# Rebalancing of DMA queues, start-up constant loads and PSUM pool use around the layer boundaries of the two-layer trunk

A Trainium2 kernel in Tile, reviewed for correctness before it was run.

## The reference

~~~python
import math
import jax, jax.numpy as jnp
from jax import lax
import numpy as np
D_MODEL = 1024
BATCH = 1
SEQ = 1024
DEPTH = 2
N_EVEN = (DEPTH + 1) // 2
N_ODD = DEPTH // 2
D_FF = 4 * D_MODEL
NORM_EPS = 1e-5
SSD_WIDTH = D_MODEL
SSD_HEAD_DIM = 64
SSD_HEADS = SSD_WIDTH // SSD_HEAD_DIM
SSD_GROUPS = 2
SSD_STATE = 128
SSD_CONV = 4
SSD_CHUNK = 128
SSD_XBC = SSD_WIDTH + 2 * SSD_GROUPS * SSD_STATE
SSD_IN = SSD_WIDTH + SSD_XBC + SSD_HEADS
GMLP_WIDTH = D_MODEL
GMLP_GROUPS = 8
GMLP_GROUP_DIM = GMLP_WIDTH // GMLP_GROUPS
GMLP_CHUNK = 128
EVEN_IN = SSD_IN + 2 * GMLP_WIDTH
EVEN_MIX = SSD_WIDTH + GMLP_WIDTH
CONF_WIDTH = D_MODEL
CONF_KERNEL = 31
HGRN_HEADS = 8
HGRN_EXPAND = 128
HGRN_HEAD_V = D_MODEL // HGRN_HEADS
HGRN_K = HGRN_HEADS * HGRN_EXPAND
HGRN_V = HGRN_HEADS * HGRN_HEAD_V
HGRN_CHUNK = 64
ODD_IN = 2 * CONF_WIDTH + 2 * HGRN_K + 2 * HGRN_V
ODD_MIX = CONF_WIDTH + HGRN_V
kernel_name = "hybrid_ssd_gmlp_conformer_hgrn2_trunk"
def rmsnorm(x, g):
    xf = x.astype(jnp.float32)
    y = xf * lax.rsqrt(jnp.mean(xf * xf, axis=-1, keepdims=True) + NORM_EPS)
    return (y * g).astype(x.dtype)
def layernorm(x, g, b):
    xf = x.astype(jnp.float32)
    mu = jnp.mean(xf, axis=-1, keepdims=True)
    var = jnp.mean(jnp.square(xf - mu), axis=-1, keepdims=True)
    return ((xf - mu) * lax.rsqrt(var + NORM_EPS) * g + b).astype(x.dtype)
def causal_depthwise_conv(x, w, b):
    width = w.shape[0]
    xp = jnp.pad(x, ((0, 0), (width - 1, 0), (0, 0)))
    y = lax.conv_general_dilated(xp, w[:, None, :].astype(x.dtype), window_strides=(1,), padding="VALID",
                                 dimension_numbers=("NWC", "WIO", "NWC"), feature_group_count=x.shape[-1])
    return y + b
def ssd_mixer(proj, conv_w, conv_b, dt_bias, a_log, d_skip, norm_g):
    bsz, seqlen, _ = proj.shape
    nc, q = seqlen // SSD_CHUNK, SSD_CHUNK
    g, hpg, p, n = SSD_GROUPS, SSD_HEADS // SSD_GROUPS, SSD_HEAD_DIM, SSD_STATE
    z, xbc, dt = jnp.split(proj, [SSD_WIDTH, SSD_WIDTH + SSD_XBC], axis=-1)
    xbc = jax.nn.silu(causal_depthwise_conv(xbc, conv_w, conv_b))
    xs, bm, cm = jnp.split(xbc, [SSD_WIDTH, SSD_WIDTH + g * n], axis=-1)
    xs = xs.astype(jnp.float32).reshape(bsz, nc, q, g, hpg, p)
    bm = bm.astype(jnp.float32).reshape(bsz, nc, q, g, n)
    cm = cm.astype(jnp.float32).reshape(bsz, nc, q, g, n)
    dt = jax.nn.softplus(dt.astype(jnp.float32).reshape(bsz, nc, q, g, hpg) + dt_bias.reshape(g, hpg))
    a = -jnp.exp(a_log.astype(jnp.float32)).reshape(g, hpg)
    acs = jnp.cumsum(dt * a, axis=2)
    xdt = xs * dt[..., None]
    causal = jnp.tril(jnp.ones((q, q), dtype=bool))
    seg = acs[:, :, :, None] - acs[:, :, None, :]
    lmat = jnp.exp(jnp.where(causal[:, :, None, None], seg, -jnp.inf))
    cb = jnp.einsum("bclgn,bcsgn->bclsg", cm, bm)
    y_diag = jnp.einsum("bclsgj,bcsgjp->bclgjp", cb[..., None] * lmat, xdt)
    decay_to_end = jnp.exp(acs[:, :, -1:] - acs)
    decay_from_start = jnp.exp(acs)
    chunk_decay = jnp.exp(acs[:, :, -1])
    def step(h, inp):
        b_c, c_c, x_c, dte, dfs, cd = inp
        y_off = jnp.einsum("blgn,bgjpn,blgj->blgjp", c_c, h, dfs)
        h = h * cd[..., None, None] + jnp.einsum("blgn,blgj,blgjp->bgjpn", b_c, dte, x_c)
        return h, y_off
    h0 = jnp.zeros((bsz, g, hpg, p, n), jnp.float32)
    sw = lambda t: jnp.moveaxis(t, 1, 0)
    _, y_off = lax.scan(step, h0, (sw(bm), sw(cm), sw(xdt), sw(decay_to_end), sw(decay_from_start), sw(chunk_decay)))
    y = y_diag + jnp.moveaxis(y_off, 0, 1) + d_skip.astype(jnp.float32).reshape(g, hpg)[:, :, None] * xs
    y = y.reshape(bsz, seqlen, SSD_WIDTH) * jax.nn.silu(z.astype(jnp.float32))
    yg = y.reshape(bsz, seqlen, g, SSD_WIDTH // g)
    yg = yg * lax.rsqrt(jnp.mean(yg * yg, axis=-1, keepdims=True) + NORM_EPS)
    return (yg.reshape(bsz, seqlen, SSD_WIDTH) * norm_g).astype(proj.dtype)
def gmlp_mixer(proj, ln_g, ln_b, w_s, b_s):
    bsz, seqlen, _ = proj.shape
    nc, q = seqlen // GMLP_CHUNK, GMLP_CHUNK
    u, v = jnp.split(jax.nn.gelu(proj, approximate=False), 2, axis=-1)
    v = layernorm(v, ln_g, ln_b).reshape(bsz, nc, q, GMLP_GROUPS, GMLP_GROUP_DIM)
    causal = jnp.tril(jnp.ones((q, q), dtype=bool))
    w = jnp.where(causal[None], w_s, 0.0)
    mixed = jnp.einsum("gts,bcsgd->bctgd", w, v) + jnp.transpose(b_s)[:, :, None]
    return (u * mixed.reshape(bsz, seqlen, GMLP_WIDTH)).astype(proj.dtype)
def conformer_conv_mixer(proj, conv_w, conv_b, ln_g, ln_b):
    a, gate = jnp.split(proj, 2, axis=-1)
    h = a * jax.nn.sigmoid(gate)
    h = causal_depthwise_conv(h, conv_w, conv_b)
    return jax.nn.silu(layernorm(h, ln_g, ln_b)).astype(proj.dtype)
def hgrn2_mixer(proj, lower_bound, norm_g):
    bsz, seqlen, _ = proj.shape
    nc, c, h, dk, dv = seqlen // HGRN_CHUNK, HGRN_CHUNK, HGRN_HEADS, HGRN_EXPAND, HGRN_HEAD_V
    qx, fx, ix, gx = jnp.split(proj, [HGRN_K, 2 * HGRN_K, 2 * HGRN_K + HGRN_V], axis=-1)
    fx = fx.astype(jnp.float32).reshape(bsz, nc, c, h, dk)
    lb = lower_bound.reshape(h, dk)
    log_f = jnp.logaddexp(jnp.log(lb), jnp.log1p(-lb) + jax.nn.log_sigmoid(fx))
    k = (1.0 - lb) * jax.nn.sigmoid(-fx)
    qv = qx.astype(jnp.float32).reshape(bsz, nc, c, h, dk) * (dk ** -0.5)
    iv = ix.astype(jnp.float32).reshape(bsz, nc, c, h, dv)
    bcum = jnp.cumsum(log_f, axis=2)
    mid = bcum[:, :, c // 2:c // 2 + 1]
    qg = qv * jnp.exp(bcum - mid)
    kg = k * jnp.exp(mid - bcum)
    causal = jnp.tril(jnp.ones((c, c), dtype=bool))
    att = jnp.where(causal, jnp.einsum("bnthk,bnshk->bnhts", qg, kg), 0.0)
    o_intra = jnp.einsum("bnhts,bnshv->bnthv", att, iv)
    q_dec = qv * jnp.exp(bcum)
    k_dec = k * jnp.exp(bcum[:, :, -1:] - bcum)
    chunk_decay = jnp.exp(bcum[:, :, -1])
    def step(s, inp):
        qd, kd, vc, cd = inp
        o = jnp.einsum("blhk,bhkv->blhv", qd, s)
        s = s * cd[..., None] + jnp.einsum("blhk,blhv->bhkv", kd, vc)
        return s, o
    s0 = jnp.zeros((bsz, h, dk, dv), jnp.float32)
    sw = lambda t: jnp.moveaxis(t, 1, 0)
    _, o_inter = lax.scan(step, s0, (sw(q_dec), sw(k_dec), sw(iv), sw(chunk_decay)))
    o = (o_intra + jnp.moveaxis(o_inter, 0, 1)).reshape(bsz, seqlen, h, dv)
    o = o * lax.rsqrt(jnp.mean(o * o, axis=-1, keepdims=True) + NORM_EPS) * norm_g.reshape(h, dv)
    o = o.reshape(bsz, seqlen, HGRN_V) * jax.nn.silu(gx.astype(jnp.float32))
    return o.astype(proj.dtype)
def setup_inputs(seed: int = 0) -> dict:
    key = jax.random.key(seed)
    ks = iter(jax.random.split(key, 32))
    nrm = lambda shape, scale: jax.random.normal(next(ks), shape, jnp.float32) * scale
    gain = lambda shape: 1.0 + nrm(shape, 0.02)
    dt0 = jnp.exp(jax.random.uniform(next(ks), (N_EVEN, SSD_HEADS), jnp.float32, math.log(1e-3), math.log(1e-1)))
    return {
        "x": nrm((BATCH, SEQ, D_MODEL), 1.0),
        "even_w_in": nrm((N_EVEN, D_MODEL, EVEN_IN), D_MODEL ** -0.5),
        "even_w_out": nrm((N_EVEN, EVEN_MIX, D_MODEL), EVEN_MIX ** -0.5),
        "ssd_conv_w": nrm((N_EVEN, SSD_CONV, SSD_XBC), SSD_CONV ** -0.5),
        "ssd_conv_b": nrm((N_EVEN, SSD_XBC), 0.02),
        "ssd_dt_bias": dt0 + jnp.log(-jnp.expm1(-dt0)),
        "ssd_a_log": jnp.log(jax.random.uniform(next(ks), (N_EVEN, SSD_HEADS), jnp.float32, 1.0, 16.0)),
        "ssd_d": gain((N_EVEN, SSD_HEADS)),
        "ssd_norm_g": gain((N_EVEN, SSD_WIDTH)),
        "gmlp_ln_g": gain((N_EVEN, GMLP_WIDTH)),
        "gmlp_ln_b": nrm((N_EVEN, GMLP_WIDTH), 0.02),
        "gmlp_w_s": nrm((N_EVEN, GMLP_GROUPS, GMLP_CHUNK, GMLP_CHUNK), GMLP_CHUNK ** -0.5),
        "gmlp_b_s": gain((N_EVEN, GMLP_GROUPS, GMLP_CHUNK)),
        "odd_w_in": nrm((N_ODD, D_MODEL, ODD_IN), D_MODEL ** -0.5),
        "odd_w_out": nrm((N_ODD, ODD_MIX, D_MODEL), ODD_MIX ** -0.5),
        "conf_conv_w": nrm((N_ODD, CONF_KERNEL, CONF_WIDTH), CONF_KERNEL ** -0.5),
        "conf_conv_b": nrm((N_ODD, CONF_WIDTH), 0.02),
        "conf_ln_g": gain((N_ODD, CONF_WIDTH)),
        "conf_ln_b": nrm((N_ODD, CONF_WIDTH), 0.02),
        "hgrn_lb_logits": nrm((N_ODD, HGRN_K), 0.1),
        "hgrn_norm_g": gain((N_ODD, HGRN_V)),
        "mix_norm_g": gain((DEPTH, D_MODEL)),
        "ffn_norm_g": gain((DEPTH, D_MODEL)),
        "ffn_w1": nrm((DEPTH, D_MODEL, D_FF), D_MODEL ** -0.5),
        "ffn_w2": nrm((DEPTH, D_FF, D_MODEL), D_FF ** -0.5),
        "final_norm_g": gain((D_MODEL,)),
    }
def reference(x, even_w_in, even_w_out, ssd_conv_w, ssd_conv_b, ssd_dt_bias, ssd_a_log, ssd_d, ssd_norm_g,
              gmlp_ln_g, gmlp_ln_b, gmlp_w_s, gmlp_b_s, odd_w_in, odd_w_out, conf_conv_w, conf_conv_b,
              conf_ln_g, conf_ln_b, hgrn_lb_logits, hgrn_norm_g, mix_norm_g, ffn_norm_g, ffn_w1, ffn_w2,
              final_norm_g):
    lb_all = jnp.cumsum(jax.nn.softmax(hgrn_lb_logits.astype(jnp.float32), axis=0), axis=0)
    lb_all = lb_all - lb_all[:1]
    for layer in range(DEPTH):
        h = rmsnorm(x, mix_norm_g[layer])
        if layer % 2 == 0:
            e = layer // 2
            proj = h @ even_w_in[e]
            ssd_y = ssd_mixer(proj[..., :SSD_IN], ssd_conv_w[e], ssd_conv_b[e], ssd_dt_bias[e],
                              ssd_a_log[e], ssd_d[e], ssd_norm_g[e])
            gmlp_y = gmlp_mixer(proj[..., SSD_IN:], gmlp_ln_g[e], gmlp_ln_b[e], gmlp_w_s[e], gmlp_b_s[e])
            y = jnp.concatenate([ssd_y, gmlp_y], axis=-1) @ even_w_out[e]
        else:
            o = layer // 2
            proj = h @ odd_w_in[o]
            conf_y = conformer_conv_mixer(proj[..., :2 * CONF_WIDTH], conf_conv_w[o], conf_conv_b[o],
                                          conf_ln_g[o], conf_ln_b[o])
            hgrn_y = hgrn2_mixer(proj[..., 2 * CONF_WIDTH:], lb_all[o], hgrn_norm_g[o])
            y = jnp.concatenate([conf_y, hgrn_y], axis=-1) @ odd_w_out[o]
        x = x + y
        h = rmsnorm(x, ffn_norm_g[layer])
        x = x + jnp.square(jax.nn.relu(h @ ffn_w1[layer])) @ ffn_w2[layer]
    return rmsnorm(x, final_norm_g)
_first_inputs = setup_inputs
def setup_inputs(seed=0):
    import zlib
    import numpy as np
    out = dict(_first_inputs(seed))
    spreads = {}
    factors = {'ssd_conv_b': 3.106,
     'ssd_d': 6.889,
     'ssd_norm_g': 4.572,
     'gmlp_ln_g': 8.0,
     'gmlp_ln_b': 8.0,
     'gmlp_b_s': 6.787,
     'conf_conv_b': 6.217,
     'conf_ln_g': 8.0,
     'conf_ln_b': 8.0,
     'hgrn_norm_g': 8.0,
     'final_norm_g': 2.798}
    for name, (base, spread) in spreads.items():
        noise = np.random.default_rng([zlib.crc32(name.encode()), seed]).standard_normal(out[name].shape)
        drawn = base * np.exp(spread * noise) if base else spread * noise
        out[name] = __import__('jax').numpy.asarray(drawn.astype(out[name].dtype))
    for name, factor in factors.items():
        out[name] = (out[name] * factor).astype(out[name].dtype)
    return out
_narrow_inputs = setup_inputs
def setup_inputs(seed=0):
    out = dict(_narrow_inputs(seed))
    wider = {'ssd_d': 4.39,
     'ssd_norm_g': 3.85,
     'gmlp_ln_g': 4.77,
     'gmlp_ln_b': 5.1,
     'gmlp_b_s': 3.87,
     'conf_ln_g': 6.04,
     'conf_ln_b': 6.07,
     'hgrn_norm_g': 7.33,
     'ffn_norm_g': 7.71,
     'final_norm_g': 3.16}
    for name, times in wider.items():
        mean = out[name].mean()
        out[name] = (mean + times * (out[name] - mean)).astype(out[name].dtype)
    return out
_drawn_inputs = setup_inputs
def setup_inputs(seed=0):
    import zlib
    import numpy as np
    out = dict(_drawn_inputs(seed))
    spreads = {}
    factors = {}
    for name, (base, spread) in spreads.items():
        noise = np.random.default_rng([zlib.crc32(name.encode()), seed]).standard_normal(out[name].shape)
        drawn = base * np.exp(spread * noise) if base else spread * noise
        out[name] = __import__('jax').numpy.asarray(drawn.astype(out[name].dtype))
    for name, factor in factors.items():
        out[name] = (out[name] * factor).astype(out[name].dtype)
    return out
~~~

## The kernel before

This version passed the check below.

Parts that the change does not touch are left out, as marked.

~~~python
from collections import deque
import concourse.bass as bass
import concourse.tile as tile
from concourse import mybir
F32 = mybir.dt.float32
F32R = mybir.dt.float32r
BF16 = mybir.dt.bfloat16
U32 = mybir.dt.uint32
AF = mybir.ActivationFunctionType
ALU = mybir.AluOpType
PSUM = bass.MemoryType.PSUM
DRAM = bass.MemoryType.DRAM
P = 128
D = 1024
T = 1024
HALF = 512
NT = 8
EPS = 1e-5
FF = 4096
WB = 1040
VEC = [
    ("mixg0", 8), ("mixg1", 8), ("ffng0", 8), ("ffng1", 8), ("fing", 8),
# ... lines 23 to 25 left out
VOFF, NV = {}, 0
# ... lines 27 to 31 left out
HP = 500
SEGW = (slice(0, 512), slice(512, 768), slice(768, 1024))
SEGS = tuple(slice(i, i + 256) for i in range(0, 1024, 256))
# ... lines 35 to 40 left out
class Trunk:
# ... lines 42 to 55 left out
    def slot(self, name="s"):
        return self.sp.tile([P, 1024], F32, tag="s", name=self.nm(name))
    def mm_ps(self):
        return self.psA.tile([P, HALF], F32, tag="mm", name=self.nm("mm"))
    def sm_ps(self):
        return self.psB.tile([P, HALF], F32, tag="sm", name=self.nm("sm"))
    def small(self, shape, tag, bufs=2, dt=F32):
        if shape == [P, 256]:
            return self.kp.tile(shape, F32, tag="h2", bufs=self.nh2, name=self.nm(tag))
        if shape == [P, HALF] or shape[1:] == [4, P]:
            sq = tag == "sq"
            t = self.kp.tile([P, HALF], F32, tag=tag if sq else "hs", bufs=self.nsq if sq else self.nhs, name=self.nm(tag))
            return t if len(shape) == 2 else t.rearrange("p (a b) -> p a b", b=P)
        if shape == [P, P]:
            return self.kp.tile(shape, F32, tag="qs", bufs=14, name=self.nm(tag))
        return self.kp.tile(shape, dt, tag=tag, bufs=bufs, name=self.nm(tag))
# ... lines 72 to 77 left out
    def wop(self, name):
        return self.wp.tile([P, WB], F32, tag="wo", bufs=2 * self.nwh, name=self.nm(name))
    def wraw(self, src):
        t = self.wp.tile([P, WB], F32, tag="wr", bufs=self.nwr, name=self.nm("wr"))
# ... lines 82 to 169 left out
    def norm_tile(self, st, r, rs, i):
# ... lines 171 to 180 left out
        else:
            nc.sync.dma_start(self.out[i][:, r], lo)
    def norm_fin(self, st, r):
        rs = self.norm_fac(st, r)
        for i in range(NT):
# ... lines 186 to 226 left out
    def acts(self, st):
        return list(zip(st["hi"], st["lo"]))
    def out_chunk(self, wsrc, acts, X, norm=None, fill=0, segs=(hs(0), hs(1))):
        nc = self.nc
        wino = norm is not None and "ops" in norm
# ... lines 232 to 261 left out
    def combine(self, w):
        n = w.shape[0]
        s = [self.dp.tile([n, P, T], F32, name=self.nm("ws")) for _ in range(4)]
# ... lines 265 to 271 left out
    def background(self, ap, n):
        if not self.bg:
            return
        t = self.kp.tile([P, 1], F32, tag="gate", bufs=1, name=self.nm("gate"))
# ... lines 276 to 280 left out
    def ffn_in(self, l, st, hid, load):
        nc, ops, tt = self.nc, st["ops"], self.nc.vector.tensor_tensor
        w1, nhead = self.a["w1"][l], self.nhead
        L, H = slice(0, HALF), slice(HALF, 2 * HALF)
# ... lines 285 to 334 left out
        def square(t, src=None):
            self.last_relu = nc.scalar.activation(t, t if src is None else src, AF.Relu)
            nc.scalar.activation(t, t, AF.Square)
        def put(name, u, src, eng=nc.scalar):
            eng.dma_start(hid[name][u // 2][:, u % 2 * HALF:u % 2 * HALF + HALF], src)
        def neg_sub(o, x, w):
            nc.vector.scalar_tensor_tensor(o, x, -1.0, w, ALU.mult, ALU.subtract)
        def unit(u, ws):
# ... lines 343 to 356 left out
            prod(pa, ws(), "T3", False, True)
            s3 = snap(pa)
            h1 = self.slot("hid")
            tt(h1[:, H], s3, s5, ALU.add)
# ... lines 361 to 366 left out
            tt(h2[:, H], h0[:, L], h0[:, H], ALU.subtract)
            put("N1", u, h2[:, H], nc.gpsimd)
            neg_sub(h2[:, L], h2[:, H], h1[:, H])
            put("N2", u, h2[:, L], nc.gpsimd)
            tt(h0[:, H], h1[:, H], h0[:, H], ALU.subtract)
            put("T3", u, h0[:, H], nc.gpsimd)
            prod(pa, ws(), "T4", False, True)
            square(h1[:, L], pa)
            put("B21", u, h1[:, L])
            neg_sub(h2[:, L], h2[:, L], h1[:, L])
            put("N4", u, h2[:, L], nc.gpsimd)
        units = [unit(u, nextw) for u in range(FF // P // 2)]
        late = lambda *names: [f(name) for name in names for f in st["late"]]
# ... lines 380 to 393 left out
    def ffn(self, l, st, xd, norm_g):
        nc, tt = self.nc, self.nc.vector.tensor_tensor
        w2 = self.a["w2"][l]
        L, H = hs(0), hs(1)
        hid = {n: self.dp.tile([NT, P, T], F32, name=self.nm("hid")) for n in ("B11", "B21", "N2", "N1", "T3", "B22", "N4")}
        ws = self.wsum
        ready = {}
        def hload(name, m):
            t, hh, hl = self.slot("ft"), self.slot("fh"), self.slot("fl")
            nc.gpsimd.dma_start(t, hid[name][m])
            with self.tc.high_priority(HP):
                self.split(t, hh, hl)
# ... lines 406 to 411 left out
        X = [self.slot("x") for _ in range(NT)]
        box = {}
        def prod(ps, w, name, c, first, cols):
            mm = nc.tensor.matmul
            wh, wl = w
            for k in range(8):
                hh, hl = ready[name, c * 4 + k // 2]
                r = slice(k % 2 * HALF + cols.start, k % 2 * HALF + cols.stop)
                cw = slice(k * P, k * P + P)
                st_, sp_ = first and c == 0 and k == 0, (c == 1 or name == "N4") and k == 7
                out = ps[:, cols]
                part = cols.stop - cols.start < HALF
                mm(out, R(wh[:, cw]), R(hh[:, r]), start=st_, stop=part, skip_group_check=not first)
                mm(out, R(wh[:, cw]), R(hl[:, r]), start=False, stop=part, skip_group_check=not first)
                mm(out, R(wl[:, cw]), R(hh[:, r]), start=False, stop=part or sp_, skip_group_check=not first)
        def fin(i, r, ps, sign):
            x = X[i][:, r]
            t = self.small([P, r.stop - r.start], "xr")
            if ps is None:
                nc.sync.dma_start(t, xd[i][:, r])
            with self.tc.high_priority(HP):
                if ps is None:
                    tt(x, x, rs[:, r], ALU.mult)
                    tt(x, t, x, ALU.add if sign > 0 else ALU.subtract)
                else:
                    tt(t, ps, rs[:, r], ALU.mult)
                    tt(x, x, t, ALU.add if sign > 0 else ALU.subtract)
                self.norm_sq(box["norm"], i, r)
        def copy(x, ps):
            with self.tc.high_priority(HP):
                nc.scalar.copy(x, ps)
        def add(x, ps):
            with self.tc.high_priority(HP):
                tt(x, x, ps, ALU.add)
        pa, pc = [None] * 4, [None] * 4
        plan = (("B11", w2[:, 0]), ("B21", w2[:, 1]), ("N2", ws[1]), ("N1", ws[0]), ("T3", ws[2]), ("B22", ws[3]),
                ("N4", w2[:, 3]))
# ... lines 449 to 452 left out
                for m in range(4 * c, 4 * c + 4):
                    if (plan[n][0], m) not in ready:
                        hload(plan[n][0], m)
        ask(0)
        for i, (n, c) in enumerate(order):
            name, wsrc = plan[n]
            ask(i + 1)
            if i == 2:
                box["norm"] = norm_g(X)
            if n == 5 and c == 0:
                for o in range(4, NT):
                    nc.sync.dma_start(X[o][:, L], xd[o][:, L])
            if n == 6 and c == 1:
                w = [self.wload(wsrc[2 * o + c]) for o in range(4)]
                for r in SEGS[:2]:
                    for o in range(4):
                        prod(pa[o], w[o], name, c, False, r)
                        fin(o + 4, r, pa[o][:, r], -1)
                    if r.start == 0:
                        self.norm_fin(box["norm"], r)
                continue
            for o in range(4):
                w = self.wload(wsrc[2 * o + c])
                if c == 0 and n == 0:
                    pa[o] = self.mm_ps()
                elif c == 0 and n in (1, 3):
                    pc[o] = self.sm_ps()
                ps = pc[o] if n in (1, 3, 5) else pa[o]
                prod(ps, w, name, c, n in (0, 1, 3), L)
                if (n, o) == (6, 1):
                    rsH = self.norm_fac(box["norm"], H)
                    for j in range(3):
                        self.norm_tile(box["norm"], H, rsH, j)
                if c == 0:
                    continue
                if n == 0:
                    copy(X[o][:, L], ps)
                elif n == 1:
                    add(X[o][:, L], ps)
                    fin(o, L, None, 1)
                elif n == 2:
                    copy(X[o][:, H], ps)
                elif n == 3:
                    copy(X[o + 4][:, H], ps)
                elif n == 4:
                    add(X[o + 4][:, H], ps)
                    fin(o + 4, H, None, -1)
                else:
                    add(X[o][:, H], ps)
                    fin(o, H, None, 1)
            if n == 6:
                for j in range(3, NT):
                    self.norm_tile(box["norm"], H, rsH, j)
            for m in range(4 * c, 4 * c + 4):
                del ready[name, m]
        return X, box["norm"]
    def dt_prep(self, after):
        nc = self.nc
# ... lines 511 to 513 left out
        al = self.kp.tile([P, 32], F32, tag="al", bufs=1, name="al")
        nc.sync.dma_start(al, self.a["dta"])
        v3 = lambda t: t.rearrange("p (c h) -> p c h", h=16)
        nc.vector.tensor_tensor(v3(dt), v3(self.dtraw), bcast_mid(al[:, :16], NT), ALU.add)
# ... lines 518 to 531 left out
        ea = self.kp.tile([P, 16], F32, tag="ea", bufs=1, name="ea")
# ... lines 533 to 535 left out
        nc.vector.tensor_tensor(v3(t1), v3(dt), bcast_mid(ea, NT), ALU.mult)
        ps = self.sm_ps()
        nc.tensor.matmul(ps[:, :n], self.tri, t1, start=True, stop=True)
        pt = self.sm_ps()
        nc.tensor.matmul(pt[:, :n], self.ones, t1, start=True, stop=True)
        acs, cd, dd = f("acs"), f("cd"), f("dd")
        nc.vector.tensor_copy(acs, ps[:, :n])
        nc.vector.tensor_tensor(dd, pt[:, :n], acs, ALU.subtract)
        nc.scalar.activation(dd, dd, AF.Exp)
        nc.scalar.activation(cd, pt[:, :n], AF.Exp)
        nc.vector.tensor_tensor(dd, dd, dt, ALU.mult)
        pa = self.sm_ps()
        nc.tensor.transpose(pa[:, :P], acs, self.ident)
        at, et = f("at"), f("et")
        nc.vector.tensor_copy(at, pa[:, :P])
        nc.scalar.activation(et, pa[:, :P], AF.Exp)
        self.acs_d = self.dp.tile([P, P], F32, name="acs_d")
        self.dfs_d = self.dp.tile([P, P], F32, name="dfs_d")
        nc.sync.dma_start(self.acs_d, at)
        nc.sync.dma_start(self.dfs_d, et)
        self.dt, self.acs, self.cd, self.dtdte = dt, acs, cd, dd
    def load_x(self, X, seg, tiles=range(NT)):
        r = slice(seg * 256, seg * 256 + 256)
        for i in tiles:
            self.nc.sync.dma_start(X[i][:, r], self.a["xT"][i][:, r])
    def gmlp(self, st):
        nc, a = self.nc, self.a
        acts = self.acts(st)
        V = [self.slot("v") for _ in range(NT)]
        self.dtraw = self.small([P, P], "dtraw")
        mv = self.kp.tile([P, 16], F32, tag="mv", bufs=1, name="mv")
        rc = self.kp.tile([P, 8], F32, tag="rc", bufs=1, name="rc")
        rv = self.kp.tile([P, 8], F32, tag="rv", bufs=1, name="rv")
        def one(ws, q, t):
            ps = self.mm_ps()
            self.dense_tok(ps, ws, acts, t, 260)
            vq, rt = V[t][:, q * 256:(q + 1) * 256], rc[:, t:t + 1]
            dt = self.dtraw[:, t * 16:t * 16 + 16]
            if q < 2:
                nc.scalar.copy(vq, ps[:, :256])
            else:
                nc.scalar.activation(vq, ps[:, :256], AF.Gelu, scale=rt)
            nc.vector.tensor_copy(dt[:, q * 4:q * 4 + 4], ps[:, 256:260])
# ... lines 579 to 592 left out
                nc.vector.tensor_scalar(V[t], V[t], mv[:, 2 * t:2 * t + 1], rv[:, t:t + 1], ALU.subtract, ALU.mult)
                nc.vector.tensor_tensor(V[t], V[t], ln[0], ALU.mult)
                nc.vector.tensor_tensor(V[t], V[t], ln[1], ALU.add)
        def first(r):
            for i in range(NT):
                self.scaled_split(st["X"][i][:, r], self.v(st["g"], i), st["hi"][i][:, r], st["lo"][i][:, r])
        def squares(r):
            for i in range(NT):
                self.norm_sq(st, i, r)
        def factors():
            ps = self.sm_ps()
            for t in range(NT):
                nc.tensor.matmul(ps[:, t:t + 1], st["acc"][:, t * P:t * P + P], self.ones[:, 0:1], start=True, stop=True)
            self.rstd(ps[:, :NT], rc, 1.0 / D, [P, NT])
        seg = lambda j: slice(256 * j, 256 * j + 256)
        wq = [[], []]
        for kh in range(2):
            wq[0].append(self.wload(a["wv"][0, kh], 1))
            self.load_x(st["X"], 0, range(4 * kh, 4 * kh + 4))
        first(seg(0))
        self.load_x(st["X"], 1)
        for kh in range(2):
            wq[1].append(self.wload(a["wv"][1, kh], 1))
        self.load_x(st["X"], 2)
        self.load_x(st["X"], 3)
        first(seg(1))
        for j in range(4):
            for q in range(2):
                for t in range(2 * j, 2 * j + 2):
                    one(wq[q], q, t)
            if j < 2:
                first(seg(j + 2))
            squares(seg(j))
        ln = self.slot("lng"), self.slot("lnb")
        nc.sync.dma_start(ln[0], a["lng"])
        nc.sync.dma_start(ln[1], a["lnb"])
        for q in range(2, 4):
            w = [self.wload(a["wv"][q, kh]) for kh in range(2)]
            if q == 2:
                self.lnexp(self.sq)
# ... lines 633 to 637 left out
        def mix(g, ug):
            sh = [P, P]
            wsr, wst, bst = self.small(sh, "wsr", 2), self.small(sh, "wst", 2), self.small(sh, "bs", 2)
            gs = slice(g * P, (g + 1) * P)
            nc.sync.dma_start(wsr, a["wst"][:, gs])
            nc.sync.dma_start(bst, a["bs"][:, gs])
            nc.vector.memset(wst, 0.0)
            nc.vector.copy_predicated(wst, self.tri_u, wsr)
            for half in range(2):
                r = hs(half)
                ps = self.sm_ps()
                for c in range(4):
                    nc.tensor.matmul(ps[:, c * P:(c + 1) * P], V[half * 4 + c][:, gs], wst, start=True, stop=True)
# ... lines 651 to 653 left out
                nc.vector.tensor_tensor(ug[:, r], t, ug[:, r], ALU.mult)
            nc.sync.dma_start(self.gmd[g], ug)
        def uproj(g):
            w = self.wload(a["wu"][g])
            ug = self.slot("ug")
            for half in range(2):
                ps = self.mm_ps()
                self.dense(ps, w, acts, hs(half))
                nc.vector.tensor_tensor(ug[:, hs(half)], ps, self.rows[:, hs(half)], ALU.mult)
# ... lines 663 to 679 left out
    def xbc(self, b, acts, fill):
# ... lines 681 to 683 left out
        for half in range(2):
            ps = self.mm_ps()
            self.dense(ps, w, acts, hs(half))
            self.last_evac = nc.vector.tensor_tensor(st[:, hs(half)], ps, self.rows[:, hs(half)], ALU.mult)
# ... lines 688 to 692 left out
    def ssd_chunks(self, g, Y, B, C):
        nc = self.nc
        Y4 = Y[4 * g:4 * g + 4]
        b8 = lambda t: t.rearrange("p (h e) -> p h e", e=64)
        box = {}
        def prep(c):
            r = slice(c * P, (c + 1) * P)
            hc = slice(c * 16 + g * 8, c * 16 + g * 8 + 8)
            A = self.slot("A")
            A3 = A.rearrange("p (h l) -> p h l", l=P)
            nc.sync.dma_start(A3, self.acs_d[c * 16 + g * 8:c * 16 + g * 8 + 8, :].partition_broadcast(P))
            df = self.small([P, 4, P], "df", 2)
            for j in range(2):
                src = self.dfs_d.rearrange("(q j) l -> j q l", j=2)[j, c * 8 + g * 4:c * 8 + g * 4 + 4, :]
                nc.sync.dma_start(df[64 * j:64 * j + 64], src.partition_broadcast(64))
            for h in range(8):
                col = c * 16 + g * 8 + h
                nc.vector.tensor_scalar(A3[:, h, :], A3[:, h, :], self.acs[:, col:col + 1], 0.0, ALU.subtract, ALU.min)
            nc.scalar.activation(A, A, AF.Exp)
            px = self.sm_ps()
            for i in range(4):
                nc.tensor.transpose(px[:, i * P:(i + 1) * P], Y4[i][:, r], self.ident)
            xd, xe = self.small([P, HALF], "xd", 2), self.small([P, HALF], "xe", 2)
            nc.vector.tensor_tensor(b8(xd), b8(px), bcast_last(self.dt[:, hc], 64), ALU.mult)
            nc.vector.tensor_tensor(b8(xe), b8(px), bcast_last(self.dtdte[:, hc], 64), ALU.mult)
            pc = self.sm_ps()
            nc.tensor.transpose(pc[:, :P], B[:, r], self.ident)
            nc.tensor.matmul(pc[:, P:2 * P], B[:, r], C[:, r], start=True, stop=True)
# ... lines 721 to 723 left out
            nc.vector.tensor_tensor(A3, A3, bcast_mid(cb, 8), ALU.mult)
            box[c] = (A3, df, xd, xe, bt)
        def state(c):
            r = slice(c * P, (c + 1) * P)
# ... lines 728 to 738 left out
            if c < NT - 1:
                pst = self.sm_ps()
                nc.tensor.matmul(pst, bt, xe, start=True, stop=True)
                hn = self.small([P, HALF], "hT", 2)
                if c == 0:
                    nc.vector.tensor_copy(hn, pst)
                else:
                    nc.vector.tensor_tensor(b8(hn), b8(hT), bcast_last(self.cd[:, hc], 64), ALU.mult)
                    nc.vector.tensor_tensor(hn, hn, pst, ALU.add)
                box["hT"] = hn
            box[c] += (yd,)
        def diag(c):
            r = slice(c * P, (c + 1) * P)
            A3, df, xd, xe, bt, yd = box.pop(c)
            py = self.sm_ps()
            for i in range(4):
                for j in range(2):
# ... lines 756 to 758 left out
            if c > 0:
                nc.vector.tensor_tensor(yd, yd, py, ALU.add)
            src = yd if c > 0 else py
            for i in range(4):
                nc.vector.scalar_tensor_tensor(Y4[i][:, r], Y4[i][:, r], self.v("dsk", 4 * g + i),
# ... lines 764 to 774 left out
    def ssd(self, st, norm_g):
        nc, a = self.nc, self.a
        acts = self.acts(st)
        Y = [None] * NT
        hi, lo = [None] * NT, [None] * NT
        def xgroup(g, fill):
            B, C = self.xbc(8 + g, acts, fill), self.xbc(10 + g, acts, fill)
# ... lines 782 to 784 left out
        def gate(g, after):
            for i in range(4 * g, 4 * g + 4):
                zs = self.slot("zl")
                with self.tc.issue_after(after.ins):
                    nc.sync.dma_start(zs, self.zd[i])
                nc.vector.tensor_tensor(Y[i], Y[i], zs, ALU.mult)
                yield
        def group_norm(g):
            acc = self.slot("gacc")
            for i in range(4 * g, 4 * g + 4):
                for half in range(2):
                    r = hs(half)
                    if i % 4 == 0:
                        nc.scalar.activation(acc[:, r], Y[i][:, r], AF.Square)
                    else:
                        t = self.small([P, HALF], "sq")
                        sq = nc.scalar.activation(t, Y[i][:, r], AF.Square)
# ... lines 802 to 819 left out
        def zproj(i, fill):
            w = self.wload(a["wz"][i])
            zs = self.slot("zs")
            for half in range(2):
                ps = self.mm_ps()
                self.dense(ps, w, acts, hs(half))
                nc.vector.tensor_tensor(zs[:, hs(half)], ps, self.rows[:, hs(half)], ALU.mult)
                ev = nc.scalar.activation(zs[:, hs(half)], zs[:, hs(half)], AF.Silu)
                self.unit(fill)
            nc.sync.dma_start(self.zd[i], zs)
            self.background(zs, 3)
            return ev
        BC = xgroup(0, 0)
        self.steps.append(self.ssd_chunks(0, Y, *BC))
        for i in range(4):
            last = zproj(i, 1.5)
        BC = xgroup(1, 1)
        self.drain()
        self.steps.append(gate(0, self.last_evac))
        self.steps.append(group_norm(0))
        self.steps.append(self.ssd_chunks(1, Y, *BC))
        for i in range(4, 8):
            last = zproj(i, 1.5)
        self.steps.append(gate(1, last))
        self.steps.append(group_norm(1))
        X = [self.slot("x") for _ in range(NT)]
        norm = norm_g(X)
        def gmload(c):
            gm = []
            for g in range(4 * c, 4 * c + 4):
                t, gh, gl = self.slot("gt"), self.slot("gh"), self.slot("gl")
                with self.tc.issue_after(last.ins):
                    nc.sync.dma_start(t, self.gmd[g])
                self.split(t, gh, gl)
                gm.append((gh, gl))
            return gm
        gm = gmload(0)
        with self.tc.issue_after(last.ins):
            for o in range(NT):
                nc.sync.dma_start(X[o], a["xT"][o])
        self.lnexp(last)
        self.out_chunk([a["wog"][0]], [gm], X, fill=1.5)
        gm = gmload(1)
        self.out_chunk([a["wog"][1], a["wos"][0]], [gm, group_split(0)], X, fill=3)
        self.drain()
        self.out_chunk([a["wos"][1]], [group_split(1)], X, norm=norm, segs=SEGW)
        return X, norm
    def lower_bound(self):
        nc = self.nc
        o = VOFF["lbl"]
        lg = self.vec[:, o:o + 8]
        f = lambda n: self.kp.tile([P, 8], F32, tag=n, bufs=1, name=n)
        e, s, lb, t = f("lb_e"), f("lb_s"), f("lb"), f("lb_t")
# ... lines 873 to 880 left out
        nc.scalar.activation(t, t, AF.Ln)
        nc.vector.tensor_scalar(e, lb, 0.0, 1e30, ALU.is_equal, ALU.mult)
        nc.vector.tensor_tensor(self.lb_nlog, e, t, ALU.subtract)
        nc.vector.tensor_scalar(t, lb, -1.0, 1.0, ALU.mult, ALU.add)
        nc.vector.tensor_scalar(t, t, 1e-18, None, ALU.max)
        nc.scalar.activation(self.lb_k, t, AF.Ln)
        nc.vector.tensor_scalar(self.lb_nk, self.lb_k, -1.0, None, ALU.mult)
        nc.vector.tensor_tensor(self.lb_d, self.lb_k, self.lb_nlog, ALU.add)
        nc.vector.tensor_scalar(self.lb_d, self.lb_d, -1.0, None, ALU.mult)
    def conf_pair(self, i):
        nc = self.nc
        wa = self.wload(self.a["wca"][i])
        wg = self.wload(self.a["wcg"][i])
        st = self.slot("ag")
        return wa, wg, st
    def conf_half(self, i, ws, half, acts, fill=0, nlow=0, fin=None):
        nc = self.nc
        wa, wg, st = ws
        pa = self.mm_ps()
        self.dense(pa, wa, acts, hs(half))
        self.unit(fill, nlow)
        if fin is not None:
            self.norm_fin(fin, SEGS[1])
        pg = self.mm_ps()
        self.dense(pg, wg, acts, hs(half))
        sg = self.small([P, HALF], "sq")
        nc.scalar.activation(sg, pg, AF.Sigmoid)
        nc.vector.tensor_tensor(st[:, hs(half)], pa, sg, ALU.mult)
        self.background(st[:, hs(half)], 4)
        self.unit(fill, nlow)
    def conv31(self, i, st):
        nc = self.nc
        box = {}
        def tap(k):
            w = self.v("kw", (30 - k) * 8 + i)
            if k == 0:
                box["d"] = self.slot("cy")
                nc.vector.tensor_scalar(box["d"], st, w, self.v("kb", i), ALU.mult, ALU.add)
            else:
                d = box["d"][:, k:]
                nc.vector.scalar_tensor_tensor(d, st[:, :T - k], w, d, ALU.mult, ALU.add)
        def done():
            nc.sync.dma_start(self.cyd[i], box["d"])
            if i == 0:
                self.cacc = self.slot("cacc")
                nc.vector.tensor_copy(self.cacc, box["d"])
            else:
                nc.vector.tensor_tensor(self.cacc, self.cacc, box["d"], ALU.add)
        for k in range(31):
            self.lows.append(lambda k=k: tap(k))
        self.lows.append(done)
    def hgrn_proj(self, h, acts):
# ... lines 933 to 938 left out
        for half in range(2):
            r = hs(half)
            ps = self.mm_ps()
            self.dense(ps, wf, acts, r)
            act(B[:, r], ps, AF.Abs)
# ... lines 944 to 958 left out
        N = self.slot("hN")
# ... lines 960 to 964 left out
        for half in range(2):
            ps = self.mm_ps()
            self.dense(ps, wq, acts, hs(half))
            hd["qlast"] = act(q[:, hs(half)], ps, AF.Copy, scale=float(P) ** -0.5)
# ... lines 969 to 974 left out
        hd.update(qg=qg, kg=kg, cf=cf)
        wi = [self.wload(a["wig"][h, kh]) for kh in range(2)]
        iv, sg = self.slot("iv"), self.slot("sg")
        iv3, sg3 = iv.rearrange("p (c v) -> p c v", v=P), sg.rearrange("p (c v) -> p c v", v=P)
        for t in range(0, NT, 2):
            ps = self.mm_ps()
            self.dense_tok(ps[:, 0:256], wi, acts, t, 256)
            self.dense_tok(ps[:, 256:512], wi, acts, t + 1, 256)
# ... lines 983 to 988 left out
    def hgrn_core(self, h, hd):
# ... lines 990 to 993 left out
        for half in range(2):
            ps = self.sm_ps()
            for c in range(4):
                nc.tensor.transpose(ps[:, b(c)], kg[:, b(half * 4 + c)], self.ident)
# ... lines 998 to 1000 left out
        for half in range(2):
            ps = self.sm_ps()
            for c in range(4):
                m = b(half * 4 + c)
# ... lines 1005 to 1012 left out
        V = [self.slot("V"), self.slot("V")]
        vv = lambda n: V[n // 8][:, b(n % 8)]
        nc.vector.memset(vv(0), 0.0)
        Z = None
        for q8 in range(2):
            ps = [self.sm_ps(), self.sm_ps()]
            for n in range(q8 * 8, min(q8 * 8 + 8, 15)):
                pr = slice((n % 2) * 64, (n % 2) * 64 + 64)
                nc.tensor.matmul(ps[n % 2][:, b((n // 2) % 4)], kt[n // 8][pr, b((n // 2) % 4)], iv[pr, b(n // 2)],
                                 start=True, stop=True)
            for n in range(q8 * 8, min(q8 * 8 + 8, 15)):
                src = ps[n % 2][:, b((n // 2) % 4)]
                zn = self.small([P, P], "Z")
                if n == 0:
                    nc.vector.tensor_copy(zn, src)
                else:
                    nc.vector.scalar_tensor_tensor(zn, Z, cf[:, n:n + 1], src, ALU.mult, ALU.add)
                nc.scalar.activation(vv(n + 1), zn, AF.Copy, scale=cf[:, n + 1:n + 2])
                Z = zn
# ... lines 1032 to 1037 left out
        for half in range(2):
            r = hs(half)
            ps = self.sm_ps()
            for c in range(4):
                p = half * 4 + c
                nc.tensor.matmul(ps[:, b(c)], at[half][:, b(c)], iv[:, b(p)], start=(c == 0), stop=False, skip_group_check=True)
            for n in range(half * 8, half * 8 + 8):
                pr = slice(64 * (n % 2), 64 * (n % 2) + 64)
                nc.tensor.matmul(ps[pr, b((n // 2) % 4)], qg[:, n * 64:(n + 1) * 64], vv(n), start=False, stop=True,
                                 skip_group_check=True)
            s2 = self.small([P, HALF], "s2")
            sq = nc.scalar.activation(s2, ps, AF.Square)
            nc.vector.tensor_tensor(o[:, r], ps, hd["sg"][:, r], ALU.mult)
            nc.vector.tensor_reduce(ss[:, half * 4:half * 4 + 4], s2.rearrange("p (c v) -> p c v", v=P),
                                    mybir.AxisListType.X, ALU.add)
            yield
        self.lnexp(sq)
        self.rstd(ss, rs, 1.0 / P, [P, 8])
        nc.vector.tensor_tensor(o3, o3, bcast_last(rs, P), ALU.mult)
        nc.gpsimd.dma_start(self.hgd[h], o)
        yield
    def hgrn_load(self, h, gate):
        nc = self.nc
        b = lambda n: slice(n * P, (n + 1) * P)
        o, yh, yl = self.slot("ol"), self.slot("hyh"), self.slot("hyl")
        with self.tc.issue_after(gate.ins):
            nc.gpsimd.dma_start(o, self.hgd[h])
        for half in range(2):
            r = hs(half)
            ps = self.sm_ps()
            for c in range(4):
                nc.tensor.transpose(ps[:, b(c)], o[:, b(half * 4 + c)], self.ident)
            with self.tc.high_priority(HP):
                self.scaled_split(ps, self.v("hng", h), yh[:, r], yl[:, r])
        return yh, yl
    def conf_centre(self, CY):
        nc = self.nc
        tt = nc.vector.tensor_tensor
        acc = self.cacc
        for half in range(2):
# ... lines 1078 to 1081 left out
            for i in range(NT):
                tt(CY[i][:, r], CY[i][:, r], mu, ALU.subtract)
                if i == 0:
                    nc.scalar.activation(acc[:, r], CY[i][:, r], AF.Square)
                else:
                    t = self.small([P, HALF], "sq")
                    self.csq = nc.scalar.activation(t, CY[i][:, r], AF.Square)
# ... lines 1089 to 1111 left out
    def odd(self, st, norm_g):
# ... lines 1113 to 1116 left out
        for i in range(2):
            t = self.small([P, HALF], "att")
            nc.gpsimd.memset(t, 0.0)
            self.att.append(t)
        self.hgd = self.dp.tile([NT, P, T], F32, name="hgd")
        prs = [self.conf_pair(i) for i in range(2)]
        self.conf_half(0, prs[0], 1, acts, fin=st)
        self.conf_half(1, prs[1], 1, acts)
        for i in range(2):
# ... lines 1126 to 1136 left out
        X = [self.slot("x") for _ in range(NT)]
        gate = hd["last"]
        norm = norm_g(X)
        CH = [None] * NT
        CY = []
        HG = []
        for h in range(4):
            HG.append(self.hgrn_load(h, hd["qlast"] if h < 2 else gate))
            self.unit(2)
        self.drain_low()
        for i in range(NT):
            t = self.slot("cyl")
            with self.tc.issue_after(gate.ins):
                if i % 2 == 0:
                    for o in range(i // 2 * 2, i // 2 * 2 + 2):
                        nc.sync.dma_start(X[o], self.xd[1][o])
                nc.sync.dma_start(t, self.cyd[i])
            CY.append(t)
        HG2 = []
# ... lines 1156 to 1163 left out
        HG = HG2
# ... lines 1165 to 1168 left out
        self.out_chunk([a["woh"][1]], [HG], X, fill=1)
        while CH[3] is None:
            self.unit(1)
        self.out_chunk([a["woc"][0]], [CH[:4]], X, fill=1)
        self.drain()
        self.out_chunk([a["woc"][1]], [CH[4:]], X, norm=norm, segs=SEGW)
        return X, norm
    def dump(self, X):
        for i in range(NT):
            self.nc.sync.dma_start(self.out[i], X[i])
    def build(self):
        tc, nc, a = self.tc, self.nc, self.a
        with tc.tile_pool(name="kp", bufs=1) as self.kp, tc.tile_pool(name="wp", bufs=1) as self.wp, \
                tc.tile_pool(name="sp", bufs=self.nslots) as self.sp, \
                tc.tile_pool(name="psA", bufs=4, space=PSUM) as self.psA, \
                tc.tile_pool(name="psB", bufs=4, space=PSUM) as self.psB, \
                tc.tile_pool(name="dp", bufs=1, space=DRAM) as self.dp:
            self.vec = self.kp.tile([P, NV], F32, name="vec")
            cm = self.kp.tile([P, 512], F32, name="cm")
            self.rmask = self.kp.tile([P, T], BF16, name="rmask")
            nc.gpsimd.memset(self.rmask, 1.0)
            nc.gpsimd.memset(self.rmask.rearrange("p (n c) -> p n c", c=64)[:, :, 0:1], 0.0)
            X = [self.slot("x") for _ in range(NT)]
            nc.scalar.dma_start(self.vec, a["vec"])
            nc.scalar.dma_start(cm, a["cmat"])
            self.ident, self.tri, self.ones = cm[:, 0:P], cm[:, P:2 * P], cm[:, 2 * P:3 * P]
            self.tri_u, self.blk_u = self.tri.bitcast(U32), cm[:, 3 * P:4 * P].bitcast(U32)
            self.xd = [self.dp.tile([NT, P, T], F32, name=f"xd{i}") for i in range(3)]
            self.zd = self.dp.tile([NT, P, T], F32, name="zd")
            self.cyd = self.dp.tile([NT, P, T], F32, name="cyd")
            self.gmd = self.dp.tile([NT, P, T], F32, name="gmd")
            st = self.norm_start(X, "mixg0")
            for i in range(NT):
                st["lo"][i], st["hi"][i] = self.slot("hl"), self.slot("hh")
            self.combine(a["w2"][0])
            self.gmlp(st)
            X, norm = self.ssd(st, lambda X: self.wino_start(X, "ffng0", self.xd[0]))
            if self.stop == 1:
                return self.dump(X)
            X, norm = self.ffn(0, norm, self.xd[0], lambda X: self.norm_start(X, "mixg1"))
            if self.stop == 2:
                return self.dump(X)
            for o in range(NT):
                nc.sync.dma_start(self.xd[1][o], X[o])
            self.combine(a["w2"][1])
            X, norm = self.odd(norm, lambda X: self.wino_start(X, "ffng1", self.xd[2]))
            if self.stop == 3:
                return self.dump(X)
            X, norm = self.ffn(1, norm, self.xd[2], lambda X: self.norm_start(X, "fing", False))
            self.norm_fin(norm, SEGS[1])
def layout(inputs):
    import numpy as np
# ... lines 1221 to 1235 left out
    r = {}
    r["xT"] = np.ascontiguousarray(f("x")[0].T).reshape(NT, P, T)
    parts = {
        "mixg0": cols(f("mix_norm_g")[0]), "mixg1": cols(f("mix_norm_g")[1]),
# ... lines 1240 to 1245 left out
    }
    r["vec"] = np.ascontiguousarray(np.concatenate([parts[n] for n, _ in VEC], axis=1))
    eye = np.eye(P, dtype=np.float32)
    tri = np.triu(np.ones((P, P), np.float32))
    blk = np.zeros((P, P), np.float32)
    blk[:64, :64] = blk[64:, 64:] = tri[:64, :64]
    r["cmat"] = np.concatenate([eye, tri, np.ones((P, P), np.float32), blk], axis=1)
    r["wv"] = np.stack([tok([vv[:, 256 * q:256 * q + 256], dt[:, 4 * q:4 * q + 4]]) for q in range(4)])
    r["wu"] = blocks(u)
# ... lines 1255 to 1273 left out
def kernel(**inputs):
    import numpy as _np
    import concourse.bacc as _bacc
    import concourse.tile as _tile
    from concourse import mybir as _mybir
    from concourse.bass_utils import run_bass_kernel_spmd as _run
    nc = _bacc.Bacc("TRN2", target_bir_lowering=False, num_devices=1, dynamic_dma_scratch_size=1024)
    arrays, aps = {}, {}
    for name, a in layout(inputs).items():
        arrays[f"in_{name}_dram"] = a
        aps[name] = nc.dram_tensor(f"in_{name}_dram", a.shape, _mybir.dt.from_np(a.dtype), kind="ExternalInput").ap()
    out = nc.dram_tensor("out_0_dram", (NT, P, T), F32, kind="ExternalOutput").ap()
# ... lines 1286 to 1291 left out
~~~

## The change

The change shortens stalls at the start of the kernel and at the seams between its stages. Only the first 16 columns of the parameter vector are loaded up front; the rest and the constant matrices follow the first activation segments, some of which now go through the ScalarE queue. The gMLP reload and the last two HGRN stores change DMA queue. The first conformer projection takes its two accumulators from the other PSUM pool, and the first-quarter normalisation at the end of the FFN is issued after both quarter-width product passes.

~~~diff
--- before.py
+++ after.py
@@ -467,10 +467,9 @@
                 for r in SEGS[:2]:
                     for o in range(4):
                         prod(pa[o], w[o], name, c, False, r)
                         fin(o + 4, r, pa[o][:, r], -1)
-                    if r.start == 0:
-                        self.norm_fin(box["norm"], r)
+                self.norm_fin(box["norm"], SEGS[0])
                 continue
             for o in range(4):
                 w = self.wload(wsrc[2 * o + c])
                 if c == 0 and n == 0:
@@ -553,12 +552,12 @@
         self.dfs_d = self.dp.tile([P, P], F32, name="dfs_d")
         nc.sync.dma_start(self.acs_d, at)
         nc.sync.dma_start(self.dfs_d, et)
         self.dt, self.acs, self.cd, self.dtdte = dt, acs, cd, dd
-    def load_x(self, X, seg, tiles=range(NT)):
+    def load_x(self, X, seg, tiles=range(NT), eng=None):
         r = slice(seg * 256, seg * 256 + 256)
         for i in tiles:
-            self.nc.sync.dma_start(X[i][:, r], self.a["xT"][i][:, r])
+            (eng or self.nc.sync).dma_start(X[i][:, r], self.a["xT"][i][:, r])
     def gmlp(self, st):
         nc, a = self.nc, self.a
         acts = self.acts(st)
         V = [self.slot("v") for _ in range(NT)]
@@ -607,11 +606,13 @@
         seg = lambda j: slice(256 * j, 256 * j + 256)
         wq = [[], []]
         for kh in range(2):
             wq[0].append(self.wload(a["wv"][0, kh], 1))
-            self.load_x(st["X"], 0, range(4 * kh, 4 * kh + 4))
+            self.load_x(st["X"], 0, range(4 * kh, 4 * kh + 4), nc.sync if kh == 0 else nc.scalar)
         first(seg(0))
         self.load_x(st["X"], 1)
+        nc.sync.dma_start(self.vec[:, 16:], a["vec"][:, 16:])
+        nc.sync.dma_start(self.cm, a["cmat"])
         for kh in range(2):
             wq[1].append(self.wload(a["wv"][1, kh], 1))
         self.load_x(st["X"], 2)
         self.load_x(st["X"], 3)
@@ -848,9 +849,9 @@
             gm = []
             for g in range(4 * c, 4 * c + 4):
                 t, gh, gl = self.slot("gt"), self.slot("gh"), self.slot("gl")
                 with self.tc.issue_after(last.ins):
-                    nc.sync.dma_start(t, self.gmd[g])
+                    nc.gpsimd.dma_start(t, self.gmd[g])
                 self.split(t, gh, gl)
                 gm.append((gh, gl))
             return gm
         gm = gmload(0)
@@ -895,14 +896,14 @@
         return wa, wg, st
     def conf_half(self, i, ws, half, acts, fill=0, nlow=0, fin=None):
         nc = self.nc
         wa, wg, st = ws
-        pa = self.mm_ps()
+        pa = self.mm_ps() if fin is None else self.sm_ps()
         self.dense(pa, wa, acts, hs(half))
         self.unit(fill, nlow)
         if fin is not None:
             self.norm_fin(fin, SEGS[1])
-        pg = self.mm_ps()
+        pg = self.mm_ps() if fin is None else self.sm_ps()
         self.dense(pg, wg, acts, hs(half))
         sg = self.small([P, HALF], "sq")
         nc.scalar.activation(sg, pg, AF.Sigmoid)
         nc.vector.tensor_tensor(st[:, hs(half)], pa, sg, ALU.mult)
@@ -1053,9 +1054,9 @@
             yield
         self.lnexp(sq)
         self.rstd(ss, rs, 1.0 / P, [P, 8])
         nc.vector.tensor_tensor(o3, o3, bcast_last(rs, P), ALU.mult)
-        nc.gpsimd.dma_start(self.hgd[h], o)
+        (nc.gpsimd if h < 6 else nc.sync).dma_start(self.hgd[h], o)
         yield
     def hgrn_load(self, h, gate):
         nc = self.nc
         b = lambda n: slice(n * P, (n + 1) * P)
@@ -1183,15 +1184,14 @@
                 tc.tile_pool(name="psA", bufs=4, space=PSUM) as self.psA, \
                 tc.tile_pool(name="psB", bufs=4, space=PSUM) as self.psB, \
                 tc.tile_pool(name="dp", bufs=1, space=DRAM) as self.dp:
             self.vec = self.kp.tile([P, NV], F32, name="vec")
-            cm = self.kp.tile([P, 512], F32, name="cm")
+            cm = self.cm = self.kp.tile([P, 512], F32, name="cm")
             self.rmask = self.kp.tile([P, T], BF16, name="rmask")
             nc.gpsimd.memset(self.rmask, 1.0)
             nc.gpsimd.memset(self.rmask.rearrange("p (n c) -> p n c", c=64)[:, :, 0:1], 0.0)
             X = [self.slot("x") for _ in range(NT)]
-            nc.scalar.dma_start(self.vec, a["vec"])
-            nc.scalar.dma_start(cm, a["cmat"])
+            nc.scalar.dma_start(self.vec[:, :16], a["vec"][:, :16])
             self.ident, self.tri, self.ones = cm[:, 0:P], cm[:, P:2 * P], cm[:, 2 * P:3 * P]
             self.tri_u, self.blk_u = self.tri.bitcast(U32), cm[:, 3 * P:4 * P].bitcast(U32)
             self.xd = [self.dp.tile([NT, P, T], F32, name=f"xd{i}") for i in range(3)]
             self.zd = self.dp.tile([NT, P, T], F32, name="zd")
~~~

## The check

The check is the build for the chip, then a run in the instruction-level simulator with its race detector on. The run must end, and the outputs must be finite and agree with the reference within bounds. The ways it can end:

A. it passes
B. a data race: two accesses to the same memory (SBUF, PSUM or DRAM) that nothing orders, a PSUM bank conflict among them
C. a semaphore race: a wait that different increments can meet, or an increment or clear that is not ordered with a wait and can change what the wait sees
D. deadlock or hang: instructions wait on each other for ever, whether the build finds the cycle, the simulator stops, or the run times out
E. NaN or inf turns up in an output or on the way
F. wrong values: finite, but they differ from the reference by more than the check allows
G. a read of memory that was never written or still holds another tile's data, or an access out of bounds
H. the build refuses the kernel: no space, an operand or instruction that the hardware rules do not allow, or a check of the builder such as low-precision accumulation
I. the chip stops the program with an error

## The review, before the run

**Late constants (most risk).** `vec[:, :16]` is still loaded in `build`. `vec[:, 16:]` and all of `cm` are now written inside `gmlp`, after `first(seg(0))`. Any earlier read in code order would see unwritten SBUF.
- Between the two points the code runs `norm_start(X, "mixg0")`, slot requests, `combine(a["w2"][0])`, two `wload`s, sixteen segment loads and `first(seg(0))`.
- `first` reads `self.v(st["g"], i)` with `g = "mixg0"`. `VEC` begins `("mixg0", 8), ("mixg1", 8)`, so it touches columns 0 to 7, inside the early 16.
- The visible uses of `ones`, `tri`, `ident` and `tri_u` are in `factors`, `dt_prep`, `mix` and the SSD and HGRN code. `factors` is only defined before the new loads, and its call falls in or after the `q == 2` pass.
- `combine` works on DRAM tiles and weights. Its body is partly hidden, so this rests on its role.
- Slicing and bitcasting `cm` before its first write is symbolic. `A3 = A.rearrange(...)` in `prep` does the same on an unwritten tile.
- The two `vec` writes are disjoint (0:16 and 16:NV) and fill the tile.

**`conf_half` on the `sm` pool.** `psB` has four banks. At the first call in `odd`, the FFN's `pc` tiles were last read in plan entry 5, so they can be released.
- If `norm_fac` draws from `sm`, the order of requests is: factor H, factor SEGS[0], `pa`, factor SEGS[1], `pg`. That is five requests for four banks.
- The fifth needs only the factor H bank back. Its reader is the `rstd` work, which depends on neither `pa` nor `pg`.
- `pa` is held until the product with `sg`, which needs `pg`. At most `pa`, one factor and `pg` are mutually tied, so three of four banks.
- If `norm_fac` draws from `mm` instead, the pressure is lower still.
- `sm_ps` and `mm_ps` have the same shape and dtype. `dense` is unchanged, and its readers are VectorE and ScalarE.
- Only the call with `fin=st` changes pool.

**`norm_fin(SEGS[0])` after the loop.**
- It reads accumulator columns 0:256. These are complete after `fin(o, L, ...)` for tiles 0–3 and the first quarter pass for tiles 4–7.
- The second pass touches columns 256:512 only.
- SEGS[1] is still finished exactly once, in `conf_half` or at the end of `build`. SEGS[0] is finished once, before the `continue`.
- `hi`/`lo` tiles get their first write in the H pass, before this block, so their slot order does not move.
- `fin` of quarter 0 and `prod` of quarter 1 share a PSUM bank as before. Tile serialises same-bank accesses of two engines within one tile.

**gMLP reload on gpsimd.** `gmd[g]` is written by `nc.sync` and read by `nc.gpsimd`. It is a Tile DRAM tile, so the read waits for the write's completion. `hid` already crosses queues this way: `put` defaults to `nc.scalar` and `hload` uses gpsimd. A [128,1024] fp32 transfer on gpsimd also already exists in `hload`, so descriptor space is no new demand.

**HGRN stores for h ≥ 6 on sync.** The reader in `hgrn_load` stays on gpsimd and depends on the same `hgd[h]` region. The `o` slot is released after the store, whichever queue issues it. Loads waiting for slots on sync cannot hold the store back at build time, because other ready work may be scheduled ahead of them.

**`load_x` through ScalarE.** Tiles 0–3 go on sync and 4–7 on scalar. Each covers a disjoint `X[i]`, so all eight are written before `first(seg(0))` reads them.

**Numerics.** No arithmetic, dtype, operand or accumulation flag changes. No SBUF tile is added; `self.cm` is another name for the same tile.

**Least trust:** the deferred `cm` and `vec[:, 16:]` loads, because one hidden early reader would be enough to fail. Every visible statement before them uses only columns 0 to 7 of `vec`. Second is slot or bank deadlock, where the count above leaves room.

Chances: A 91%, B 1%, C 1%, D 3%, E 0.5%, F 1%, G 1.5%, H 0.8%, I 0.2%.

Forecast: A

## The result

The version passed the check. It also gave the right result on a Trainium2 chip.

## Which parts matter

Each of these was run through the same check:

- the change without its part at lines 557 to 614 (from `def load_x(self, X, seg, tiles=range(NT)):`) of the kernel before: was refused by the build ("  line 1284, in kernel: with _tile.TileContext(nc) as tc:")
- the change without its part at lines 852 to 852 (from `nc.sync.dma_start(t, self.gmd[g])`) of the kernel before: passed the check

## Why

The evidence is one passing check, a correct run on a Trainium2 chip, and two runs with a part left out.

**Deferred constants.** Of these two tiles `build` now writes only `self.vec[:, :16]`, and `gmlp` later writes `self.vec[:, 16:]` and `self.cm`. Tile orders a read behind the writes traced before it, so the late loads must precede every read of those bytes in code order.

The visible reader ahead of them is `first(seg(0))`. It calls `self.v(st["g"], i)` with `"mixg0"`. `VEC` begins `("mixg0", 8), ("mixg1", 8)`, so those are columns 0 to 7. The visible uses of `self.ones`, `self.tri`, `self.ident` and `self.tri_u` run later, in `factors`, `dt_prep`, `mix` and the SSD and HGRN code.

The run without lines 557 to 614 bears on this. It keeps the shortened load in `build` but loses both late loads, so `cm` then has no visible writer. The build refused it, with a traceback line at `with _tile.TileContext(nc) as tc:`. That fits a tile that is read but never written. The printed text names neither the tile nor the rule, so this is an inference.

One small slip would be a second load from column 24, which leaves `ffng0` unwritten. The simulator fills such bytes with NaN (not run).

**First-quarter normalisation.** The call is now `self.norm_fin(box["norm"], SEGS[0])` after the loop over `SEGS[:2]`. Columns 0:256 are complete by then, because tiles 4 to 7 finish them in the first trip. The second trip touches only 256:512.

The literal segment matters. After the loop `r` is `SEGS[1]`, so keeping `r` in the moved call would finish 256:512 twice and 0:256 never. At the end of the kernel, columns 0:256 of `out` would then have no visible store (not run).

**PSUM pools.** The first `conf_half` call, with `fin=st`, takes `pa` and `pg` from `sm_ps`. That pool has `bufs=4`. By then the four `pc` tiles have had their last visible reads at plan entry 5.

`pa` is held until its product with `sg`, which needs `pg`. In between, `norm_fin` may take a bank for its factor; `norm_fac` is left out, so that it takes no more than one is an assumption. With one, three tied banks fit into four. The four `pa` tiles of the FFN stay in the `mm` pool, so this call's two accumulators no longer wait for their slots. A slip that tied five live tiles together in this pool would end in a deadlock over slots (not run).

**Queue moves.** `gmd[g]` and `hgd[h]` are Tile DRAM tiles, so the reload waits for the store whichever engine issues either. The run that left `gmload` on `nc.sync` also passed, so the gpsimd queue is not needed for a right result. Tiles 4 to 7 of segment 0 go through `nc.scalar` into their own `X[i]` slices, and all eight are issued before `first(seg(0))`.

**What stays open.** No run isolates the `conf_half`, `norm_fin` or `hgd` parts. The body of `norm_fac` and parts of `combine` and `norm_tile` are left out above, and so is the `order` list. Among the runs, what speaks for those three parts is that runs with all of them in place gave the right result: the whole version, in the check and on a chip, and the run without the part at line 852. No timing is shown, so nothing here says that the change is faster.

## On a chip

The stated chip run gave the right result, so for that run nothing about correctness is left open. Neither result shows a gain in time: by the Trainium skill's page "DMA: Bandwidth & Descriptors", transfers issued from several engines share the same 16 DMA engines, and spreading them saves only issue time.

## The review in hindsight

The forecast was right. The deciding step was walking in code order from `build` to the late loads and finding that the only visible early reader uses columns 0 to 7, inside the 16 loaded at the start. The review also named this as the place of least trust. The left-out run agrees with that choice, since dropping that part made the build refuse.

The bank count was done for both possible pools of `norm_fac`. It assumes one PSUM tile per call, which the hidden body leaves unproved.

One argument is brief: "Loads waiting for slots on sync cannot hold the store back at build time, because other ready work may be scheduled ahead of them." It holds as far as it goes: the store reads `o`, which already has its slot, so it waits for no new SBUF slot and counts as other ready work. It does not by itself show that the waiting loads get their slots.

The statement that `hi` and `lo` are first written in the H pass also leans on `norm_tile`, partly left out, and on the `order` list, which is left out. The review did not mark that as an assumption, as it did for `combine`.

## What to carry to other kernels

When a constant load is split or moved later, list every reader in code order up to the new place, with the exact columns each one reads, and check that the pieces cover the whole tile. Dropping the part that holds the late loads here turned a passing kernel into one that the build refused. When a tile request moves to another pool, count the tiles of its tag that must be live together against that tag's `bufs`. For a DRAM tile that Tile tracks, a change of issuing queue need not affect the result, as the `gmload` run shows.
